# A change to a kernel

A Trainium2 kernel in Tile for eight cores. Each change is traced through the code before it is run; then its result is given, and at the end why.

## The reference

~~~python
import jax, jax.numpy as jnp
from jax import lax
import numpy as np
D_MODEL = 1024
BATCH = 1
SEQ = 1024
DEPTH = 1
CHUNK = 128
GM_GROUPS = 8
GM_WIDTH = 512
GM_GROUP_DIM = GM_WIDTH // GM_GROUPS
N_HEADS = 8
N_KV_HEADS = 2
HEAD_DIM = 64
Q_PER_KV = N_HEADS // N_KV_HEADS
Q_WIDTH = N_HEADS * HEAD_DIM
KV_WIDTH = N_KV_HEADS * HEAD_DIM
WINDOW = 128
BLOCK = 128
N_BRANCH = 2
D_FF = ((-(-8 * D_MODEL // 3) + 255) // 256) * 256
IN_WIDTH = 2 * GM_WIDTH + Q_WIDTH + 2 * KV_WIDTH + N_BRANCH * D_MODEL
N_MOD = 6
EPS = 1e-6
NEG_INF = -1e30
kernel_name = "hybrid_gmlp_swa_alibi_adaln_encoder"
def rmsnorm(x, gain):
    xf = x.astype(jnp.float32)
    y = xf * lax.rsqrt(jnp.mean(xf * xf, axis=-1, keepdims=True) + EPS)
    return (y * gain.astype(jnp.float32)).astype(x.dtype)
def alibi_slopes():
    h = jnp.arange(1, N_HEADS + 1, dtype=jnp.float32)
    return jnp.exp2(-8.0 * h / N_HEADS)
def gmlp_branch(u, v, v_gain, w_s, b_s):
    b, s, _ = u.shape
    u = jax.nn.gelu(u)
    v = rmsnorm(jax.nn.gelu(v), v_gain)
    v = v.reshape(b, s // CHUNK, CHUNK, GM_GROUPS, GM_GROUP_DIM)
    mixed = jnp.einsum('gts,bnsgc->bntgc', w_s, v) + b_s.T[None, None, :, :, None]
    return u * mixed.reshape(b, s, GM_WIDTH)
def window_attention_branch(q, k, v, q_gain, k_gain, sink):
    b, s, _ = q.shape
    nb = s // BLOCK
    q = rmsnorm(q.reshape(b, s, N_HEADS, HEAD_DIM), q_gain)
    k = rmsnorm(k.reshape(b, s, N_KV_HEADS, HEAD_DIM), k_gain)
    v = v.reshape(b, s, N_KV_HEADS, HEAD_DIM)
    qb = q.reshape(b, nb, BLOCK, N_KV_HEADS, Q_PER_KV, HEAD_DIM)
    def band(t):
        tp = jnp.pad(t, ((0, 0), (BLOCK, BLOCK), (0, 0), (0, 0)))
        tp = tp.reshape(b, nb + 2, BLOCK, N_KV_HEADS, HEAD_DIM)
        return jnp.concatenate([tp[:, :-2], tp[:, 1:-1], tp[:, 2:]], axis=2)
    kb, vb = band(k), band(v)
    logits = jnp.einsum('bnqkgd,bnskd->bnkgqs', qb, kb).astype(jnp.float32) * (HEAD_DIM ** -0.5)
    qi = jnp.arange(BLOCK)[:, None]
    kj = jnp.arange(3 * BLOCK)[None, :]
    dist = jnp.abs(kj - BLOCK - qi)
    kpos = jnp.arange(nb)[:, None] * BLOCK - BLOCK + jnp.arange(3 * BLOCK)[None, :]
    valid = (dist <= WINDOW)[None] & ((kpos >= 0) & (kpos < s))[:, None, :]
    slopes = alibi_slopes().reshape(N_KV_HEADS, Q_PER_KV)
    bias = -slopes[:, :, None, None] * dist.astype(jnp.float32)[None, None]
    logits = jnp.where(valid[None, :, None, None], logits + bias[None, None], NEG_INF)
    sink_logit = jnp.broadcast_to(
        sink.astype(jnp.float32).reshape(1, 1, N_KV_HEADS, Q_PER_KV, 1, 1),
        logits.shape[:-1] + (1,))
    probs = jax.nn.softmax(jnp.concatenate([logits, sink_logit], axis=-1), axis=-1)[..., :-1]
    out = jnp.einsum('bnkgqs,bnskd->bnqkgd', probs.astype(vb.dtype), vb)
    return out.reshape(b, s, Q_WIDTH)
def hybrid_layer(x, c, w_ada, b_ada, norm1_g, w_in, gm_v_g, gm_w_s, gm_b_s,
                 q_norm_g, k_norm_g, attn_sink, w_a, w_b, w_o, norm2_g,
                 w_ffn_in, w_ffn_out):
    mod = jax.nn.silu(c) @ w_ada + b_ada
    sh1, sc1, gt1, sh2, sc2, gt2 = jnp.split(mod[:, None, :], N_MOD, axis=-1)
    h = rmsnorm(x, norm1_g) * (1.0 + sc1) + sh1
    z = h @ w_in
    cuts = np.cumsum([GM_WIDTH, GM_WIDTH, Q_WIDTH, KV_WIDTH, KV_WIDTH, D_MODEL]).tolist()
    u, v, q, k, va, gate_a, gate_b = jnp.split(z, cuts, axis=-1)
    a_out = gmlp_branch(u, v, gm_v_g, gm_w_s, gm_b_s) @ w_a
    b_out = window_attention_branch(q, k, va, q_norm_g, k_norm_g, attn_sink) @ w_b
    merged = jax.nn.sigmoid(gate_a) * a_out + jax.nn.sigmoid(gate_b) * b_out
    x = x + gt1 * (merged @ w_o)
    h2 = rmsnorm(x, norm2_g) * (1.0 + sc2) + sh2
    f_gate, f_up = jnp.split(h2 @ w_ffn_in, 2, axis=-1)
    x = x + gt2 * ((jax.nn.silu(f_gate) * f_up) @ w_ffn_out)
    return x
def setup_float32(seed: int = 0) -> dict:
    key = jax.random.key(0)
    ks = jax.random.split(key, 20)
    f32 = jnp.float32
    def nrm(k, shape, scale):
        return jax.random.normal(k, shape, f32) * scale
    def gain(k, shape):
        return 1.0 + 0.02 * jax.random.normal(k, shape, f32)
    L, D = DEPTH, D_MODEL
    return {
        "x": nrm(ks[0], (BATCH, SEQ, D), 1.0),
        "c": nrm(ks[1], (BATCH, D), 1.0),
        "w_ada": nrm(ks[2], (L, D, N_MOD * D), 0.5 * D ** -0.5),
        "b_ada": nrm(ks[3], (L, N_MOD * D), 0.02),
        "norm1_g": gain(ks[4], (L, D)),
        "w_in": nrm(ks[5], (L, D, IN_WIDTH), D ** -0.5),
        "gm_v_g": gain(ks[6], (L, GM_WIDTH)),
        "gm_w_s": nrm(ks[7], (L, GM_GROUPS, CHUNK, CHUNK), CHUNK ** -0.5),
        "gm_b_s": gain(ks[8], (L, GM_GROUPS, CHUNK)),
        "q_norm_g": gain(ks[9], (L, HEAD_DIM)),
        "k_norm_g": gain(ks[10], (L, HEAD_DIM)),
        "attn_sink": nrm(ks[11], (L, N_HEADS), 0.5),
        "w_a": nrm(ks[12], (L, GM_WIDTH, D), GM_WIDTH ** -0.5),
        "w_b": nrm(ks[13], (L, Q_WIDTH, D), Q_WIDTH ** -0.5),
        "w_o": nrm(ks[14], (L, D, D), D ** -0.5),
        "norm2_g": gain(ks[15], (L, D)),
        "w_ffn_in": nrm(ks[16], (L, D, 2 * D_FF), D ** -0.5),
        "w_ffn_out": nrm(ks[17], (L, D_FF, D), D_FF ** -0.5),
    }
def reference_float32(x, c, w_ada, b_ada, norm1_g, w_in, gm_v_g, gm_w_s, gm_b_s,
              q_norm_g, k_norm_g, attn_sink, w_a, w_b, w_o, norm2_g,
              w_ffn_in, w_ffn_out):
    for l in range(DEPTH):
        x = hybrid_layer(x, c, w_ada[l], b_ada[l], norm1_g[l], w_in[l], gm_v_g[l],
                         gm_w_s[l], gm_b_s[l], q_norm_g[l], k_norm_g[l], attn_sink[l],
                         w_a[l], w_b[l], w_o[l], norm2_g[l], w_ffn_in[l], w_ffn_out[l])
    return x
_drawn_inputs = setup_float32
def setup_float32(seed=0):
    import zlib
    import numpy as np
    out = dict(_drawn_inputs(seed))
    spreads = {}
    factors = {'b_ada': 2.792,
     'norm1_g': 8.0,
     'gm_v_g': 8.0,
     'gm_b_s': 8.0,
     'q_norm_g': 8.0,
     'k_norm_g': 8.0,
     'attn_sink': 8.0,
     'norm2_g': 8.0}
    for name, (base, spread) in spreads.items():
        noise = np.random.default_rng([zlib.crc32(name.encode()), seed]).standard_normal(out[name].shape)
        drawn = base * np.exp(spread * noise) if base else spread * noise
        out[name] = __import__('jax').numpy.asarray(drawn.astype(out[name].dtype))
    for name, factor in factors.items():
        out[name] = (out[name] * factor).astype(out[name].dtype)
    return out
def setup_inputs():
    return {k: jnp.asarray(v).astype(jnp.bfloat16) for k, v in setup_float32(0).items()}
def reference(**inputs):
    out = reference_float32(**{k: v.astype(jnp.float32) for k, v in inputs.items()})
    return jax.tree.map(lambda v: v.astype(jnp.bfloat16), out)
~~~

## The kernel

This version passes the check below.

~~~python
import numpy as np
import ml_dtypes
import concourse.bass as bass
import concourse.tile as tile
from concourse import mybir
from concourse.masks import make_identity
from concourse.replica_groups import logical_to_physical_core_id as l2p
from concourse.libnrt import get_dma_mask_from_physical, CoreAddress
F32 = mybir.dt.float32
BF = mybir.dt.bfloat16
ALU = mybir.AluOpType
AF = mybir.ActivationFunctionType
ET = mybir.EngineType
MUL, ADD, MIN, POW = ALU.mult, ALU.add, ALU.min, ALU.pow
EPS = 1e-6
NFT = 11
PIECES = ((0, 0, 2), (0, 2, 2), (1, 0, 1), (1, 1, 1), (1, 2, 1), (1, 3, 1))
def input_shard_spec():
    return {
        "x": (None, ("core_a", "core_b"), None),
        "c": (None, ("core_a", "core_b", "hbm")),
        "w_ada": (None, ("core_a", "core_b", "hbm"), None),
        "gm_v_g": (None, "hbm"),
        "gm_w_s": (None, "hbm", None, None),
        "gm_b_s": (None, "hbm", None),
        "attn_sink": (None, "hbm"),
        "w_a": (None, None, "hbm"),
        "w_b": (None, None, "hbm"),
        "w_o": (None, "hbm", None),
        "w_ffn_out": (None, "hbm", None),
    }
def route(arm, dst_rank):
    base = arm.logical - arm.logical % 8
    to = l2p(base + dst_rank, arm.node_id_4)
    a = CoreAddress.from_physical(to)
    return dict(pid=a.pnc, routing_id=a.rid, dma_engine_mask=get_dma_mask_from_physical(arm.pa.phys, to))
def bias_table():
    tab = np.zeros((8, 128, 768), np.float32)
    for b in range(8):
        p0 = b - b % 2
        sc = 1.0 if b % 2 == 0 else 1.0 / 16
        q = np.arange(128)[:, None]
        s = np.arange(128)[None, :]
        for i in range(2):
            for kk in range(3):
                kb, qb = p0 - 1 + i + kk, p0 + i
                dist = np.abs(kb * 128 + s - qb * 128 - q)
                ok = (dist <= 128) & (0 <= kb < 8)
                tab[b, :, i * 384 + kk * 128:i * 384 + kk * 128 + 128] = np.where(ok, dist * sc, 1e30)
    return tab.reshape(1024, 768).astype(ml_dtypes.bfloat16)
def kernel(tc, ins, outs):
    nc = tc.nc
    V, S, G, PE, SP = nc.vector, nc.scalar, nc.gpsimd, nc.tensor, nc.sync
    out = outs[0]
    tab = nc.inline_tensor(bias_table(), name="bias_base")
    g2d = nc.dram_tensor("g2d", [1024], F32)
    loads = []
    def after(d, other):
        tc.add_manual_dep(d.ins, other.ins.name, mybir.DependencyInfo(mybir.DependencyClass.Sync, mybir.DependencyReason.DATA), reason="queue depth")
    def load(dst, src, depth=3, dep=None):
        d = SP.dma_start(out=dst, in_=src)
        if dep is not None:
            after(d, dep)
        elif depth and len(loads) >= depth:
            after(d, loads[-depth])
        loads.append(d)
        return d
    def small(dst, src):
        SP.dma_start(out=dst, in_=src)
    with tc.sbuf_pool(name="sb", bufs=1) as sb, tc.sbuf_pool(name="wk", bufs=2) as wk, \
            tc.psum_pool(name="ps", bufs=8) as pp, \
            tc.manual_schedule(engines={ET.PE, ET.DVE, ET.Activation, ET.Pool, ET.SP}):
        def T(name, shape, dt=BF, on=None):
            return sb.tile(shape, dt, name=name, tag=on or name)
        def bank(shape, dt=F32):
            return pp.tile(shape, dt, name="bank", tag="bank")
        cs = T("cs", [128, 1]); ada1 = T("ada1", [128, 2048]); ada2 = T("ada2", [128, 4096])
        xs = T("xs", [128, 2, 1024])
        wqkv = T("wqkv", [128, 8, 384]); wv = T("wv", [128, 8, 256]); wu = T("wu", [128, 8, 256])
        wga = T("wga", [128, 8, 512]); wgb = T("wgb", [128, 8, 512])
        ws = T("ws", [128, 4, 128]); wsT = T("wsT", [128, 4, 128])
        base = T("base", [128, 768]); bias = T("bias", [128, 4, 768])
        wa = T("wa", [128, 4, 512]); wb = T("wb", [128, 4, 512]); wo = T("wo", [128, 4, 1024])
        wfi = [T(f"wfi{c}", [128, 2, 8, 512]) for c in range(2)]
        wfos = []
        pack = T("pack", [64, 128]); packq = T("packq", [2, 128]); sink = T("sink", [128, 4]); vgain = T("vgain", [128, 256])
        bsb = T("bsb", [128, 2, 128])
        all1 = T("all1", [128, 8, 16], F32); all2 = T("all2", [128, 8, 32], F32)
        kv = T("kv", [128, 4, 192])
        svx = T("svx", [128, 2], F32); svr = T("svr", [128, 2], F32)
        ina = T("ina", [128, 2, 2, 128]); inb = T("inb", [128, 2, 2, 128])
        inar = T("inar", [128, 2, 2, 128]); inbr = T("inbr", [128, 2, 2, 128])
        prx = T("prx", [128, 2, 8, 128])
        erx = T("erx", [128, 2, 512])
        gat = [T(f"gat{q}", [128, 4, n, 2, 128]) for q, (blk, g0, n) in enumerate(PIECES)]
        xT = T("xT", [128, 2, 8, 128]); hT = T("hT", [128, 8, 256])
        w_ada = ins["w_ada"][0]
        small(ada1[:, 0:1024], w_ada[:, 0:1024])
        small(cs[:], ins["c"][0, :].unsqueeze(1))
        small(ada1[:, 1024:2048], w_ada[:, 1024:2048])
        nhalf = T("nhalf", [128, 12], F32)
        V.memset(nhalf[:], -0.5)
        tiny = T("tiny", [128, 1], F32)
        S.activation(tiny[:], nhalf[:, 0:1], AF.Gelu_apprx_tanh)
        row = lambda nm: ins[nm][0, :].rearrange("(k p) -> k p", p=128)
        G.dma_start(out=pack[0:48, :], in_=row("b_ada"))
        for i in range(2):
            SP.dma_start(out=xs[:, i, :], in_=ins["x"][0, i * 128:i * 128 + 128, :])
        pid = SP.partition_id()
        h = pid % 2
        w_in = ins["w_in"][0].rearrange("(k p) n -> p k n", p=128)
        load(wqkv[:, 0:2, 0:256], w_in[:, 0:2, bass.ds(1024 + h * 256, 256)], depth=0)
        def load_kv(k0, dep=None):
            for j in (0, 1):
                load(wqkv[:, k0:k0 + 4, 256 + j * 64:320 + j * 64], w_in[:, k0:k0 + 4, bass.ds(1536 + j * 128 + h * 64, 64)], depth=0, dep=dep)
        warm = T("warm", [128, 512])
        V.memset(warm[:], 0.0)
        ones = T("ones", [128, 1])
        V.memset(ones[:], 1.0)
        oneb = T("oneb", [128, 128])
        V.memset(oneb[:], 1.0)
        idf = T("idf", [128, 128], F32); idb = T("idb", [128, 128])
        make_identity(nc, idf[:])
        G.dma_start(out=pack[56:64, :], in_=row("norm2_g"))
        after(S.dma_start(out=pack[48:56, :], in_=row("norm1_g")), V.tensor_copy(idb[:], idf[:]))
        wt = bank([128, 512])
        def heat(n, dst=None):
            for _ in range(n):
                PE.matmul(dst or wt[:], warm[:, 0:128], warm[:, 0:384] if dst else warm[:], start=True, stop=True)
        hq = PE.partition_id() % 2
        hd = V.partition_id() % 2
        heat(4)
        with tc.collective(replica_groups=[list(range(8))], sems=24,
                           shared_outs=[t[:] for t in (all1, all2, svr, inar, inbr, prx, erx, *gat)] + [kv[:, 0, :], kv[:, 3, :]]) as cc:
            sem = list(cc.sems)
            hp = G.partition_id() % 2
            nsem = [0]
            def newsem():
                nsem[0] += 1
                return sem[nsem[0] - 1]
            def p2p(*pairs, wait=True):
                ss = [newsem()] * len(pairs)
                for arm in tc.SwitchCoreId([ET.Pool], n=128):
                    for (dst, src), s in zip(pairs, ss):
                        cc.remote_dma(dst, src, remote_sem=s, **route(arm, arm.logical % 8 ^ 1))
                def got():
                    cc.wait_inc(ss[0], 16 * len(pairs), acquire=[dst for dst, _ in pairs])
                return got() if wait else got
            def hops(arm, src_rank):
                return bin(get_dma_mask_from_physical(l2p(arm.logical - arm.logical % 8 + src_rank, arm.node_id_4), arm.pa.phys)).count("1")
            th = T("th", [128, 1], F32); thc = T("thc", [128, 1], F32); cb = T("cb", [128, 1])
            S.activation(th[:], cs[:], AF.Tanh, scale=0.5)
            V.tensor_scalar(thc[:], th[:], 0.5, 0.5, MUL, ADD)
            V.tensor_tensor(cb[:], thc[:], cs[:], MUL)
            xh = T("xh", [128, 2, 1024])
            ss = T("ssx", [128, 2, 2], F32); sm = T("smx", [128, 2], F32); rs = T("rsx", [128, 2], F32)
            def sumsq(i):
                S.activation(xh[:, i, 0:512], xs[:, i, 0:512], AF.Square, scale=1.0 / 32, accum_out=ss[:, i, 0:1])
                V.tensor_tensor_reduce(xh[:, i, 512:1024], xs[:, i, 512:1024], xs[:, i, 512:1024], 1.0 / 1024, EPS, MUL, ADD, accum_out=ss[:, i, 1:2])
            def rstd(i):
                V.tensor_tensor(sm[:, i:i + 1], ss[:, i, 0:1], ss[:, i, 1:2], ADD)
                G.tensor_tensor(rs[:, i:i + 1], sm[:, i:i + 1], nhalf[:, 0:1], POW)
            xr = [bank([128, 8, 128], BF) for _ in range(2)]
            xp = bank([128, 8, 128], BF)
            xq = [bank([128, 3, 128]) for _ in range(3)]
            dgx = T("dgx", [128, 128])
            def xtrans(dst, src, i):
                for k in range(8):
                    PE.transpose(dst[:, k, :], src[:, i, k * 128:k * 128 + 128], idb[:])
            def gemv(w, n, m=None):
                m = m or bank([128, n])
                for j in range(n):
                    PE.matmul(m[:, j:j + 1], w[:, j * 128:j * 128 + 128], cb[:], start=True, stop=True)
                return m
            def spread(m, every, n, name):
                part = T("gm" + name, [128, n], F32)
                d = V.tensor_copy(part[:], m[:])
                sm_ = newsem()
                inc = cc.remote_dma_broadcast_einops(every[:], part[:], remote_sem=sm_, repeat="R p f -> S p R f")
                return d, lambda: cc.wait_inc(sm_, inc, acquire=[every[:]])
            def gather_mod(every, n, bias_, name):
                t = T("md" + name, [128, n], F32)
                V.tensor_reduce(t[:], every[:].rearrange("p r f -> p f r"), mybir.AxisListType.X, ADD)
                V.tensor_tensor(t[:], t[:], bias_, ADD)
                return t
            m1 = gemv(ada1, 16, wt[:, 0:16])
            sent1, got1 = spread(m1, all1, 16, "1")
            sumsq(0)
            heat(2, xq[0][:])
            xtrans(xr[0], xs, 0)
            pk = wt[:, 64:128]
            PE.matmul(pk, pack[:], idb[0:64, 0:64], start=True, stop=True)
            rstd(0)
            sumsq(1)
            xtrans(xr[1], xs, 1)
            heat(2, xq[0][:])
            vec = T("vec", [128, 64], F32)
            rstd(1)
            V.tensor_scalar(xh[:, 0, 0:512], xs[:, 0, 0:512], rs[:, 0:1], None, MUL)
            V.tensor_copy(vec[:], pk)
            heat(2)
            S.activation(xh[:, 0, 512:1024], xs[:, 0, 512:1024], AF.Copy, scale=rs[:, 0:1])
            xtrans(xp, xh, 0)
            got1()
            for i, nm in enumerate(("q_norm_g", "k_norm_g")):
                G.dma_start(out=packq[i:i + 1, :].rearrange("p (d n) -> p d n", d=2), in_=ins[nm][0:1, :].unsqueeze(1).to_broadcast([1, 2, 64]))
            G.dma_start(out=sink[:], in_=ins["attn_sink"][0, :].partition_broadcast(128))
            load(wqkv[:, 2:4, 0:256], w_in[:, 2:4, bass.ds(1024 + h * 256, 256)], dep=sent1)
            load_kv(0)
            load(wqkv[:, 4:8, 0:256], w_in[:, 4:8, bass.ds(1024 + h * 256, 256)], depth=0)
            load_kv(4)
            load(wv[:, 0:4, :], w_in[:, 0:4, bass.ds(512 + h * 256, 256)], depth=0)
            load(base[:], tab[bass.ds(pid * 128, 128), :], depth=0)
            load(wv[:, 4:8, :], w_in[:, 4:8, bass.ds(512 + h * 256, 256)], depth=5)
            load(wu[:, 0:4, :], w_in[:, 0:4, bass.ds(h * 256, 256)], depth=5)
            load(wu[:, 4:8, :], w_in[:, 4:8, bass.ds(h * 256, 256)], depth=5)
            smalls = []
            smalls.append((vgain[:], ins["gm_v_g"][0, :].partition_broadcast(128)))
            for par in (0, 1):
                smalls.append((bsb[par * 64:par * 64 + 64, :, :], ins["gm_b_s"][0].rearrange("(gp par) t -> par gp t", par=2)[par].partition_broadcast(64)))
            for w, col in ((wga, 1792), (wgb, 2816)):
                for k0 in (0, 2, 4, 6):
                    load(w[:, k0:k0 + 2, :], w_in[:, k0:k0 + 2, bass.ds(col + h * 512, 512)], depth=4 if w is wga else 3)
                    if smalls and w is wgb:
                        small(*smalls.pop(0))
                if w is wga:
                    load(ws[:], ins["gm_w_s"][0].rearrange("g t s -> t g s"))
            for k in range(0, 4096, 1024):
                load(ada2[:, k:k + 1024], w_ada[:, 2048 + k:3072 + k])
            for w, nm in ((wa, "w_a"), (wb, "w_b")):
                r = ins[nm][0]
                load(w[:, 0:2, :], r[bass.ds(h * 256, 256), :].rearrange("(k p) n -> p k n", p=128))
                load(w[:, 2:4, :], r[bass.ds(256 - h * 256, 256), :].rearrange("(k p) n -> p k n", p=128))
            for k in range(4):
                load(wo[:, k, :], ins["w_o"][0, k * 128:k * 128 + 128, :])
            w_fi = ins["w_ffn_in"][0].rearrange("(k p) n -> p k n", p=128)
            fi = lambda gu, c: w_fi[:, :, bass.ds(h * 1408 + gu * 2816 + c * 512, 512 if c < 2 else 384)]
            def load_fi(c):
                for k0 in (0, 2, 4, 6):
                    for gu in (0, 1):
                        load(wfi[c][:, gu, k0:k0 + 2, :], fi(gu, c)[:, k0:k0 + 2, :])
            def load_fi2():
                for gu, on in enumerate(("ada2", "wqkv")):
                    w = T(f"wfi2{gu}", [128, 8, 384], on=on)
                    wfi2.append(w)
                    for k0, k1 in ((0, 3), (3, 6), (6, 8)):
                        load(w[:, k0:k1, :], fi(gu, 2)[:, k0:k1, :])
            wfi2 = []
            def load_fo():
                places = ((0, 2, "xs"), (2, 2, "xh"), (4, 2, "ada1"), (6, 2, "wv"), (8, 2, "wu"), (10, 1, "hT"))
                for half in range(2):
                    if half:
                        for side, off in ((0, h), (1, 1 - h)):
                            small(gt2[:, side, :, :].unsqueeze(1), g2d[:].rearrange("(g hh c) -> hh g c", hh=2, c=128)[bass.ds(off, 1)].partition_broadcast(128))
                    for i, (f0, nf, on) in enumerate(places):
                        if half == 0:
                            w = T(f"wfo{f0}", [128, 2, nf, 512], on=on)
                            wfos.extend((w, f) for f in range(nf))
                        w = wfos[f0][0]
                        src = ins["w_ffn_out"][0, f0 * 128:(f0 + nf) * 128, half * 512:half * 512 + 512]
                        load(w[:, half, :, :], src.rearrange("(f p) n -> p f n", p=128))
            load_fi(0)
            load_fi(1)
            md1 = gather_mod(all1, 16, vec[:, 0:16], "1")
            V.tensor_scalar(dgx[:], idb[:], rs[:, 1:2], None, MUL)
            sh1 = md1[:, 0:8]
            a1 = T("a1", [128, 8], F32)
            V.scalar_tensor_tensor(a1[:], md1[:, 8:16], 1.0, vec[:, 48:56], ADD, MUL)
            for k in range(8):
                PE.matmul(xq[k // 3][:, k % 3, :], xs[:, 1, k * 128:k * 128 + 128], dgx[:], start=True, stop=True)
            for i, k in [(0, k) for k in range(8)] + [(1, 6), (1, 7)]:
                src = xp[:, k, :] if i == 0 else xq[2][:, k - 6, :]
                V.tensor_scalar(hT[:, k, i * 128:i * 128 + 128], src, a1[:, k:k + 1], sh1[:, k:k + 1], MUL, ADD)
            for k in range(6):
                S.activation(hT[:, k, 128:256], xq[k // 3][:, k % 3, :], AF.Identity, bias=sh1[:, k:k + 1], scale=a1[:, k:k + 1])
            S.activation(xT[:, 0, :, :], xr[0][:], AF.Copy)
            A = [bank([128, 384]) for _ in range(2)]
            VP = bank([128, 2, 256])
            def z_mm(out_, k, i, w):
                PE.matmul(out_, hT[:, k, i * 128:i * 128 + 128], w, start=k == 0, stop=k == 7)
            for k, i in [(0, 0), (1, 0)] + [(k + 2 * (1 - i), i) for k in range(6) for i in (1, 0)] + [(6, 1), (7, 1)]:
                z_mm(A[i][:], k, i, wqkv[:, k, :])
            uT = T("uT", [128, 2, 256])
            up = bank([128, 2, 256])
            qk = T("qk", [128, 2, 6, 64])
            ssk = T("ssk", [128, 2], F32); rk = T("rk", [128, 2], F32)
            ssq = T("ssq", [128, 2, 4], F32); rq = T("rq", [128, 2, 4], F32)
            gv = T("gv", [128, 2, 256]); vh = T("vh", [128, 2, 256])
            sqk = wk.tile([128, 2, 64], F32, name="sqk", bufs=1)
            sqq = [wk.tile([128, 4, 64], F32, name="sqq") for _ in range(2)]
            for i in range(2):
                S.activation(sqk[:, i, :], A[i][:, 256:320], AF.Square, scale=0.125, accum_out=ssk[:, i:i + 1])
            for i in range(2):
                S.activation(sqq[i][:], A[i][:, 0:256], AF.Square, scale=0.125)
            for i in range(2):
                S.activation(kv[:, 1 + i, 128:192], A[i][:, 320:384], AF.Copy)
            for j in range(4):
                V.tensor_scalar(bias[:, j, :], base[:], 2.0 ** -(j + 1), None, MUL)
            l2 = T("l2", [128, 4, 385], F32)
            gqk = T("gqk", [128, 1], F32)
            pkq = bank([128, 2], BF)
            PE.transpose(pkq[:], packq[:], idb[0:2, 0:2])
            vecq = T("vecq", [128, 2], F32)
            V.tensor_copy(vecq[:], pkq[:])
            V.scalar_tensor_tensor(gqk[:], vecq[:, 0:1], -0.125, vecq[:, 1:2], MUL, MUL)
            V.tensor_scalar(ssk[:], ssk[:], EPS, None, ADD)
            G.tensor_tensor(rk[:], ssk[:], nhalf[:, 0:2], POW)
            nsink = T("nsink", [128, 4], F32)
            V.tensor_scalar(nsink[:], sink[:], -1.0, None, MUL)
            for i in range(2):
                V.tensor_reduce(ssq[:, i, :], sqq[i][:], mybir.AxisListType.X, ADD)
            V.tensor_scalar(qk[:, 0, 4:6, :], A[0][:, 256:320].unsqueeze(1).to_broadcast([128, 2, 64]), rk[:, 0:1], None, MUL)
            V.tensor_scalar(ssq[:], ssq[:], EPS, None, ADD)
            V.tensor_scalar(qk[:, 1, 4:6, :], A[1][:, 256:320].unsqueeze(1).to_broadcast([128, 2, 64]), rk[:, 1:2], None, MUL)
            for i in range(2):
                G.tensor_tensor(rq[:, i, :], ssq[:, i, :], nhalf[:, 0:4], POW)
            for j in range(4):
                V.tensor_copy(l2[:, j, 384:385], nsink[:, j:j + 1])
            S.activation(xT[:, 1, :, :], xr[1][:], AF.Copy)
            tk = bank([128, 2, 128], BF)
            for i in range(2):
                for k in range(8):
                    if (i, k) == (1, 7):
                        for i2 in range(2):
                            PE.transpose(tk[:, i2, :], qk[:, i2, 4:6, :].rearrange("p a b -> p (a b)"), idb[:])
                    z_mm(VP[:, i, :], k, i, wv[:, k, :])
            def u_mm(t, k):
                PE.matmul(up[:, t, :], wu[:, k, t * 128:t * 128 + 128], hT[:, k, :], start=k == 0, stop=k == 7)
            V.tensor_copy(kv[:, 1:3, 0:128], tk[:])
            sh = newsem()
            for arm in tc.SwitchCoreId([ET.Pool], n=128):
                r = arm.logical % 8
                cc.remote_dma(kv[:, 3, :], kv[:, 1, :], remote_sem=sh, **route(arm, (r + 6) % 8))
                cc.remote_dma(kv[:, 0, :], kv[:, 2, :], remote_sem=sh, **route(arm, (r + 2) % 8))
                cc.wait_inc(sh, hops(arm, (r + 6) % 8) + hops(arm, (r + 2) % 8), acquire=[kv[:, 0, :], kv[:, 3, :]])
            S.activation(gv[:], VP[:], AF.Gelu_apprx_tanh)
            def vss(i):
                V.tensor_tensor_reduce(vh[:, i, :], gv[:, i, :], gv[:, i, :], 1.0, 0.0, MUL, ADD, accum_out=svx[:, i:i + 1])
            qT = T("qT", [128, 2, 2, 128])
            tq = bank([128, 2, 2, 128], BF)
            def qmul(i):
                V.tensor_tensor(qk[:, i, 0:4, :], A[i][:, 0:256].rearrange("p (a b) -> p a b", b=64), rq[:, i, :].unsqueeze(2).to_broadcast([128, 4, 64]), MUL)
            def qtrans(i):
                for hh in range(2):
                    PE.transpose(tq[:, i, hh, :], qk[:, i, 2 * hh:2 * hh + 2, :].rearrange("p a b -> p (a b)"), idb[:])
            def qevac(i):
                V.tensor_scalar(qT[:, i, :, :], tq[:, i, :, :], gqk[:, 0:1], None, MUL)
            qmul(0)
            for t in range(2):
                for k in range(8):
                    if (t, k) == (1, 4):
                        qtrans(0)
                    u_mm(t, k)
            vss(0)
            qevac(0)
            vss(1)
            got_sv = p2p((svr[:], svx[:]), wait=False)
            qmul(1)
            S.activation(uT[:], up[:], AF.Gelu_apprx_tanh)
            S.activation(tiny[:], nhalf[:, 0:1], AF.Exp)
            got_sv()
            tg = [T("tga", [128, 2, 4, 128]), T("tgb", [128, 2, 4, 128])]
            def gate_mm(s, blk, gp=None, ts=range(4)):
                w = (wga, wgb)[s]
                gp = gp or bank([128, 4, 128])
                for t in ts:
                    for k in range(8):
                        PE.matmul(gp[:, t, :], w[:, k, t * 128:t * 128 + 128], hT[:, k, blk * 128:blk * 128 + 128], start=k == 0, stop=k == 7)
                return gp
            def gate(s, blk, gp=None, t0=0):
                S.activation(tg[s][:, blk, t0:4, :], (gp or gate_mm(s, blk))[:, t0:4, :], AF.Tanh, scale=0.5)
            svt = T("svt", [128, 2], F32); rv = T("rv", [128, 2], F32)
            pr = T("pr", [128, 2, 4, 385])
            mn = T("mn", [128, 2, 4], F32); den = T("den", [128, 2, 4], F32); rd = T("rd", [128, 2, 4], F32)
            pT = T("pT", [128, 2, 3, 4, 128])
            Ls = {}
            def logit(i, j):
                L = bank([128, 384])
                p0 = (j % 2) * 64
                PE.matmul(L[:], qT[p0:p0 + 64, i, j // 2, :], kv[p0:p0 + 64, i:i + 3, 0:128], start=True, stop=True)
                Ls[i, j] = L
            def smax(i, j):
                V.tensor_tensor_reduce(l2[:, j, 0:384], Ls[i, j][:], bias[:, j, i * 384:i * 384 + 384], 1.0, nsink[:, j:j + 1], ADD, MIN, accum_out=mn[:, i, j:j + 1])
                S.activation(pr[:, i, j, :], l2[:, j, :], AF.Exp, bias=mn[:, i, j:j + 1], scale=-1.0, accum_out=den[:, i, j:j + 1])
            def sdiv(i, j):
                V.reciprocal(rd[:, i, j:j + 1], den[:, i, j:j + 1])
                V.tensor_scalar(pr[:, i, j, 0:384], pr[:, i, j, 0:384], rd[:, i, j:j + 1], None, MUL)
            def ptrans(i):
                tps = []
                for hh in range(2):
                    tp = bank([128, 2, 3, 128], BF)
                    for jj in range(2):
                        for kb in range(3):
                            PE.transpose(tp[:, jj, kb, :], pr[:, i, 2 * hh + jj, kb * 128:kb * 128 + 128], idb[:])
                    tps.append(tp)
                return tps
            def pevac(i, hh, tps, eng):
                dst = pT[:, i, :, 2 * hh:2 * hh + 2, :].rearrange("p k j q -> p j k q")
                if eng is V:
                    V.tensor_copy(dst, tps[hh][:])
                else:
                    S.activation(dst, tps[hh][:], AF.Copy)
            def av_mm(i):
                O = bank([128, 2, 128])
                for par in range(2):
                    for kb in range(3):
                        PE.matmul(O[par * 64:par * 64 + 64, :, :], kv[:, i + kb, 128:192], pT[:, i, kb, par::2, :], start=kb == 0, stop=kb == 2)
                return O
            def av_send(i, O):
                V.tensor_copy(inb[:, i, :, :], O[:])
                return p2p((inbr[:, i, :, :], inb[:, i, :, :]), wait=False)
            ma = T("ma", [128, 2, 4, 128])
            mT = T("mT", [128, 2, 4, 128])
            def merge_mm(s, blk, t0, n):
                w, own, rcv = ((wa, ina, inar), (wb, inb, inbr))[s]
                ab = bank([128, n, 128])
                for t in range(n):
                    for k in range(4):
                        rhs = own[:, blk, k, :] if k < 2 else rcv[:, blk, k - 2, :]
                        PE.matmul(ab[:, t, :], w[:, k, (t0 + t) * 128:(t0 + t + 1) * 128], rhs, start=k == 0, stop=k == 3)
                return ab
            def merge_v(s, blk, t0, n, ab):
                dst = (ma, mT)[s][:, blk, t0:t0 + n, :]
                V.scalar_tensor_tensor(dst, tg[s][:, blk, t0:t0 + n, :], 1.0, ab[:], ADD, MUL)
                if s == 1:
                    V.tensor_tensor(dst, dst, ma[:, blk, t0:t0 + n, :], ADD)
            def merge(s, blk):
                n = 4 if s == 0 else 2
                for t0 in range(0, 4, n):
                    merge_v(s, blk, t0, n, merge_mm(s, blk, t0, n))
            gp00 = gate_mm(0, 0, ts=(0,))
            for j in range(4):
                logit(0, j)
            qtrans(1)
            smax(0, 0)
            qevac(1)
            gate(0, 0, gate_mm(0, 0, gp00, (1, 2, 3)))
            wsp = bank([128, 4, 128], BF)
            for g in range(4):
                PE.transpose(wsp[:, g, :], ws[:, g, :], idb[:])
            S.activation(wsT[:], wsp[:], AF.Copy)
            logit(1, 0)
            logit(1, 1)
            gp01 = gate_mm(0, 1)
            smax(0, 1)
            V.tensor_tensor(svt[:], svr[:], svx[:], ADD)
            V.tensor_scalar(svt[:], svt[:], 1.0 / 512, EPS, MUL, ADD)
            G.tensor_tensor(rv[:], svt[:], nhalf[:, 0:2], POW)
            smax(0, 2)
            for i in range(2):
                V.scalar_tensor_tensor(vh[:, i, :], gv[:, i, :], rv[:, i:i + 1], vgain[:], MUL, MUL)
            M = bank([128, 2, 2, 128])
            for i in range(2):
                for g in range(4):
                    PE.matmul(M[(g % 2) * 64:(g % 2) * 64 + 64, i, g // 2, :], vh[:, i, g * 64:g * 64 + 64], wsT[:, g, :], start=True, stop=True)
            logit(1, 2)
            logit(1, 3)
            sdiv(0, 0)
            smax(0, 3)
            mix = wk.tile([128, 2, 2, 128], F32, name="mix", bufs=1)
            V.tensor_tensor(mix[:, 1, :, :], M[:, 1, :, :], bsb[:], ADD)
            S.activation(mix[:, 0, :, :], M[:, 0, :, :], AF.Copy)
            G.tensor_tensor(mix[:, 0, :, :], mix[:, 0, :, :], bsb[:], ADD)
            G.tensor_tensor(ina[:, 0, :, :], mix[:, 0, :, :], uT[:, :, 0:128], MUL)
            sdiv(0, 1)
            V.tensor_tensor(ina[:, 1, :, :], mix[:, 1, :, :], uT[:, :, 128:256], MUL)
            got_ina = p2p((inar[:], ina[:]), wait=False)
            gate(0, 1, gp01)
            gp10 = gate_mm(1, 0)
            smax(1, 0)
            sdiv(0, 2)
            sdiv(0, 3)
            smax(1, 1)
            gate(1, 0, gp10)
            tps = ptrans(0)
            m2 = gemv(ada2, 32)
            sdiv(1, 0)
            pevac(0, 0, tps, V)
            pevac(0, 1, tps, S)
            smax(1, 2)
            _, got2 = spread(m2, all2, 32, "2")
            got_ina()
            sdiv(1, 1)
            gp11 = gate_mm(1, 1, ts=(0, 1))
            smax(1, 3)
            O = av_mm(0)
            got_b0 = av_send(0, O)
            S.activation(tg[1][:, 1, 0:2, :], gp11[:, 0:2, :], AF.Tanh, scale=0.5)
            sdiv(1, 2)
            got2()
            sdiv(1, 3)
            merge(0, 0)
            tps = ptrans(1)
            pevac(1, 0, tps, V)
            pevac(1, 1, tps, S)
            merge(0, 1)
            got_b0()
            merge_v(1, 0, 0, 2, merge_mm(1, 0, 0, 2))
            O = av_mm(1)
            got_b1 = av_send(1, O)
            merge_v(1, 0, 2, 2, merge_mm(1, 0, 2, 2))
            got_b1()
            md2 = gather_mod(all2, 32, vec[:, 16:48], "2")
            gt1h = T("gt1h", [128, 8], F32); a2 = T("a2", [128, 8], F32)
            sh2 = md2[:, 8:16]
            V.tensor_scalar(gt1h[:], md2[:, 0:8], 0.5, None, MUL)
            V.scalar_tensor_tensor(a2[:], md2[:, 16:24], 1.0, vec[:, 56:64], ADD, MUL)
            gt2 = T("gt2", [128, 2, 4, 128], F32, on="l2")
            load_fi2()
            SP.dma_start(out=g2d[:].rearrange("(d p) -> p d", p=128), in_=md2[:, 24:32])
            load_fo()
            ptx = T("ptx", [128, 2, 8, 128])
            x1 = T("x1", [128, 2, 8, 128], on="wga")
            xa = T("xa", [128, 2, 8, 129], on="pr")
            hx = T("hx", [128, 2, 8, 129], on="pT")
            x1b = T("x1b", [128, 2, 4, 128])
            V.tensor_copy(xa[:, 0, :, 128], sh2)
            V.tensor_copy(hx[:, 0, :, 128], sh2)
            def wout(blk):
                po = [bank([128, 4, 128]) for _ in range(2)]
                for k0 in (0, 2):
                    for half in range(2):
                        for d in range(4):
                            for k in (k0, k0 + 1):
                                PE.matmul(po[half][:, d, :], wo[:, k, (half * 4 + d) * 128:(half * 4 + d + 1) * 128], mT[:, blk, k, :], start=k == 0 and d == 0, stop=k == 3 and d == 3)
                return po
            def wpost(blk, po):
                V.tensor_tensor(ptx[:, blk, 0:4, :], po[0][:], gt1h[:, 0:4].unsqueeze(2).to_broadcast([128, 4, 128]), MUL)
                for d in range(4, 8):
                    S.activation(ptx[:, blk, d, :], po[1][:, d - 4, :], AF.Copy, scale=gt1h[:, d:d + 1])
                p2p(*[(prx[:, blk, hf * 4:hf * 4 + 4, :], ptx[:, blk, hf * 4:hf * 4 + 4, :]) for hf in range(2)])
            rst = [T(f"rst{b}", [128, 128], F32) for b in range(2)]
            sq1s = []
            lo, hi = slice(0, 4), slice(4, 8)
            def xadd(blk, sl):
                V.tensor_tensor(x1[:, blk, sl, :], ptx[:, blk, sl, :], xT[:, blk, sl, :], ADD)
            def xsum(blk, sl):
                V.tensor_tensor(x1[:, blk, sl, :], x1[:, blk, sl, :], prx[:, blk, sl, :], ADD)
            def xa_s(blk):
                for d in range(4, 8):
                    S.activation(xa[:, blk, d, 0:128], x1[:, blk, d, :], AF.Copy, scale=a2[:, d:d + 1])
            def xa_v(blk):
                for d in range(4):
                    V.tensor_scalar(xa[:, blk, d, 0:128], x1[:, blk, d, :], a2[:, d:d + 1], None, MUL)
            def square(blk):
                sq1 = wk.tile([128, 8, 128], BF, name="sq1")
                sq1s.append(sq1)
                if blk == 0:
                    V.tensor_tensor(sq1[:, lo, :], x1[:, blk, lo, :], x1[:, blk, lo, :], MUL)
                    S.activation(sq1[:, hi, :], x1[:, blk, hi, :], AF.Square)
                else:
                    S.activation(sq1[:], x1[:, blk, :, :], AF.Square)
            def own_cols(blk):
                G.tensor_copy(x1b[:, blk, :, :].unsqueeze(1), x1[:, blk, :, :].rearrange("p (g hh) t -> p hh g t", hh=2)[:, bass.ds(hp, 1), :, :])
            def stats(blk):
                st = bank([128, 1])
                for d in range(8):
                    PE.matmul(st[:], sq1s[blk][:, d, :], ones[:], start=d == 0, stop=d == 7)
                ms = wk.tile([128, 1], F32, name="ms2"); r2 = wk.tile([128, 1], F32, name="r2")
                V.tensor_scalar(ms[:], st[:], 1.0 / 1024, EPS, MUL, ADD)
                G.tensor_tensor(r2[:], ms[:], nhalf[:, 0:1], POW)
                return r2
            def spread_rows(blk, r2):
                dg = wk.tile([128, 128], BF, name="dg")
                V.tensor_scalar(dg[:], idb[:], r2[:, 0:1], None, MUL)
                rp = bank([128, 128])
                PE.matmul(rp[:], oneb[:], dg[:], start=True, stop=True)
                return rp
            def norm(blk, sl):
                V.tensor_tensor(hx[:, blk, sl, 0:128], xa[:, blk, sl, 0:128], rst[blk][:].unsqueeze(1).to_broadcast([128, 4, 128]), MUL)
            act = T("act", [128, 2, NFT, 128], on="bias")
            def ffn_in(blk, p, raw=False):
                n = 129 - blk
                gu = bank([128, 2, n])
                for s in range(2):
                    w = wfi[p // 4][:, s, :, :] if p < 8 else wfi2[s]
                    for k in range(8):
                        PE.matmul(gu[:, s, :], w[:, k, (p % 4) * 128:(p % 4) * 128 + 128], (xa if raw else hx)[:, blk, k, 0:n], start=k == 0, stop=k == 7)
                return gu
            shift = T("shift", [128, NFT, 2], F32)
            todo = []
            def finish(keep=0):
                while len(todo) > keep:
                    blk, p, u, bu, sg = todo.pop(0)
                    V.scalar_tensor_tensor(act[:, blk, p, :], u, bu, sg[:], ADD, MUL)
            def ffn_act(blk, p, gu, raw=False):
                sg = wk.tile([128, 128], F32, name="sg", bufs=4)
                if blk == 0:
                    V.tensor_copy(shift[:, p, :].unsqueeze(2), gu[:, :, 128:129])
                g, u = gu[:, 0, 0:128], gu[:, 1, 0:128]
                if raw:
                    gr = wk.tile([128, 2, 128], F32, name="gr", bufs=3)
                    V.tensor_tensor(gr[:], gu[:, :, 0:128], rst[blk][:].unsqueeze(1).to_broadcast([128, 2, 128]), MUL)
                    g, u = gr[:, 0, :], gr[:, 1, :]
                S.activation(sg[:], g, AF.Silu, bias=shift[:, p, 0:1])
                todo.append((blk, p, u, shift[:, p, 1:2], sg))
                finish(1)
            def residual(blk):
                tx = bank([128, 4, 128], BF)
                for d in range(4):
                    PE.transpose(tx[:, d, :], x1b[:, blk, d, :], idb[:])
                S.activation(x1t[:, blk, :], tx[:].rearrange("p a b -> p (a b)"), AF.Copy)
            def mm(blk, g0, n, other, op=None):
                side = 1 - hq if other else hq
                op = op or bank([128, n * 128])
                for f in range(NFT):
                    w, j = wfos[f]
                    cols = w[:, g0 // 2, j, :].rearrange("p (g hh c) -> p hh g c", g=2, hh=2)[:, bass.ds(side, 1), g0 % 2:g0 % 2 + n, :]
                    PE.matmul(op[:], act[:, blk, f, :], cols, start=f == 0, stop=f == NFT - 1)
                return op
            def ffn_out_other(blk, later=False):
                sends = []
                for g0 in (0, 2):
                    op = mm(blk, g0, 2, True)
                    sl = slice(g0 * 128, g0 * 128 + 256)
                    last = V.tensor_tensor(etx[:, blk, sl], op[:], gt2[:, 1, g0:g0 + 2, :].rearrange("p g c -> p (g c)"), MUL)
                    pair = erx[:, blk, sl], etx[:, blk, sl]
                    if later:
                        sends.append((newsem(), *pair))
                        cc.wait_inc(sends[-1][0], 16, acquire=[pair[0]])
                    else:
                        p2p(pair)
                return last, sends
            wso = [T("wso0", [128, 2, NFT, 128], on="wgb"), T("wso1", [128, 2, NFT, 128], on="wo")]
            def prescale(eng, side, g, f0):
                w = wfos[f0][0]
                nf = min(2, NFT - f0)
                cols = w[:, g // 2, :, :].rearrange("p f (g hh c) -> p hh g f c", g=2, hh=2)[:, bass.ds(side, 1), g % 2, :, :]
                eng.tensor_tensor(wso[g // 2][:, g % 2, f0:f0 + nf, :].unsqueeze(1), cols, gt2[:, 0, g, :].unsqueeze(1).unsqueeze(1).to_broadcast([128, 1, nf, 128]), MUL)
            def ffn_out_own(blk, sends=()):
                mine = [(q, newsem(), g0, n) for q, (b, g0, n) in enumerate(PIECES) if b == blk]
                ops = [bank([128, n * 128]) for q, s, g0, n in mine]
                if blk == 0:
                    for op, (q, s, g0, n) in zip(ops, mine):
                        mm(blk, g0, n, False, op)
                else:
                    for op, (q, s, g0, n) in zip(ops, mine):
                        for f in range(NFT):
                            PE.matmul(op[:], act[:, blk, f, :], wso[g0 // 2][:, g0 % 2, f, :], start=f == 0, stop=f == NFT - 1)
                bs = wk.tile([128, 4, 128], F32, name="bs", bufs=1)
                wide = lambda ap, g0, n: ap[:, g0 * 128:(g0 + n) * 128].rearrange("p (g c) -> p g c", c=128)
                def rest(g0, n):
                    V.tensor_tensor(bs[:, g0:g0 + n, :], wide(erx[:, blk, :], g0, n), wide(x1t[:, blk, :], g0, n), ADD)
                def scale(i):
                    q, s, g0, n = mine[i]
                    tm = wk.tile([128, 2, 128], F32, name="tm")
                    V.tensor_tensor(tm[:, 0:n, :], wide(ops[i], 0, n), gt2[:, 0, g0:g0 + n, :], MUL)
                    return lambda: V.tensor_tensor(gat[q][:, 0, :, 0, :], tm[:, 0:n, :], bs[:, g0:g0 + n, :], ADD)
                if blk == 0:
                    for i in range(2):
                        rest(i * 2, 2)
                        scale(i)()
                else:
                    for q, s, g0, n in mine:
                        if g0 % 2 == 0:
                            rest(g0, 1)
                            rest(g0 + 1, 1)
                        V.tensor_tensor(gat[q][:, 0, :, 0, :], wide(ops[g0], 0, n), bs[:, g0:g0 + n, :], ADD)
                for arm in tc.SwitchCoreId([ET.Pool], n=128):
                    r = arm.logical % 8
                    for s, dst, src in sends:
                        cc.remote_dma(dst, src, remote_sem=s, **route(arm, r ^ 1))
                    for q, s, g0, n in mine:
                        if r:
                            for j in range(n):
                                cc.remote_dma(gat[q][:, r // 2, j, r % 2, :], gat[q][:, 0, j, 0, :], remote_sem=s, **route(arm, 0))
                        else:
                            cc.wait_inc(s, n * sum(hops(arm, o) for o in range(1, 8)), acquire=[gat[q][:]])
                return mine
            def store(mine, dep=None):
                for q, s, g0, n in mine:
                    rows = out[0].rearrange("(a b p) c -> b p a c", b=2, p=128)[PIECES[q][0]]
                    for j in range(n):
                        for r0, r1 in ((0, 4),) if q else ((0, 2), (2, 4)):
                            d = SP.dma_start(out=rows[:, r0:r1, (g0 + j) * 256:(g0 + j + 1) * 256], in_=gat[q][:, r0:r1, j, :, :].rearrange("p a hh c -> p a (hh c)"), cond=pid < 1)
                            if dep is not None:
                                after(d, dep)
            wpost(0, wout(0))
            merge_v(1, 1, 0, 2, merge_mm(1, 1, 0, 2))
            xadd(0, lo)
            gate(1, 1, gate_mm(1, 1, gp11, (2, 3)), 2)
            S.activation(tiny[:], nhalf[:, 0:1], AF.Silu)
            xadd(0, hi)
            merge_v(1, 1, 2, 2, merge_mm(1, 1, 2, 2))
            xsum(0, hi)
            xa_s(0)
            xsum(0, lo)
            xa_v(0)
            wpost(1, wout(1))
            own_cols(0)
            x1t = T("x1t", [128, 2, 512], on="tga")
            etx = T("etx", [128, 2, 512], on="tgb")
            xadd(1, lo)
            square(0)
            raw = {}
            for p in (0, 1):
                raw[0, p] = ffn_in(0, p, True)
            r2 = stats(0)
            xadd(1, hi)
            raw[0, 2] = ffn_in(0, 2, True)
            raw[0, 3] = ffn_in(0, 3, True)
            rp = spread_rows(0, r2)
            xsum(1, hi)
            xa_s(1)
            S.activation(rst[0][:], rp[:], AF.Copy)
            xsum(1, lo)
            xa_v(1)
            square(1)
            residual(0)
            own_cols(1)
            for p in (0, 1):
                raw[1, p] = ffn_in(1, p, True)
            for p in (0, 1, 2):
                ffn_act(0, p, raw[0, p], True)
            r2 = stats(1)
            norm(0, lo)
            raw[1, 2] = ffn_in(1, 2, True)
            raw[1, 3] = ffn_in(1, 3, True)
            rp = spread_rows(1, r2)
            S.activation(rst[1][:], rp[:], AF.Copy)
            norm(0, hi)
            ffn_act(0, 3, raw[0, 3], True)
            for p in range(4):
                ffn_act(1, p, raw[1, p], True)
                ffn_act(0, p + 4, ffn_in(0, p + 4))
                if p == 1:
                    norm(1, lo)
                    norm(1, hi)
            for p in range(4, 8):
                ffn_act(1, p, ffn_in(1, p))
            residual(1)
            for g in range(3):
                for f0 in range(0, NFT, 2):
                    prescale(G, hp, g, f0)
            for p in range(8, NFT):
                ffn_act(0, p, ffn_in(0, p))
                if p > 8:
                    prescale(V, hd, 3, p * 2 - 18)
            gu = ffn_in(1, 8)
            finish()
            ffn_out_other(0)
            ffn_act(1, 8, gu)
            prescale(V, hd, 3, 4)
            mine = ffn_out_own(0)
            store(mine[:1])
            prescale(V, hd, 3, 6)
            prescale(V, hd, 3, 8)
            for p in range(9, NFT):
                ffn_act(1, p, ffn_in(1, p))
                if p == 9:
                    prescale(V, hd, 3, 10)
            finish()
            last, sends = ffn_out_other(1, True)
            store(mine[1:], last)
            store(ffn_out_own(1, sends))
~~~

## The check

Each version is built for the chip and then run in the instruction-level simulator with its race detector on. The run must end, and the outputs must be finite and agree with the reference within bounds. A version can fail by a data race, a semaphore race, a deadlock, NaN or inf, wrong values, a read of memory that it has not written, or a refusal by the build. The simulator fills memory that was never written with NaN and refuses most reads of bytes that still belong to an earlier tile. Tile gives a tile its slot at its first write; tiles of one tag take their slots in the order in which the code first writes them, while other ready work may be reordered; a deadlock over slots is found when the kernel is built. The race detector takes semaphore waits and drains, with what follows from them, as order. Queue order serves between TensorE's matmuls and transposes, except in the row-tile case below; on another engine it does not order a compute instruction's write after an earlier compute instruction's read, whatever the distance. It also counts as data races, when nothing orders them, two engines on one PSUM bank and 32-partition quadrant, reads included; two matmuls from different row tiles of one tiling mode into one bank and quadrant; and two Pool instructions in which different Q7 cores both read or both write the same 16 partitions, the cores being counted from each operand's start partition. A wait on an engine's compute instruction covers its earlier compute instructions. Most reads of SBUF or PSUM bytes last written under another tensor's name are refused, padding included.

## Change 1, to the kernel above

~~~diff
--- before.py
+++ after.py
@@ -104,10 +104,10 @@
         S.activation(tiny[:], nhalf[:, 0:1], AF.Gelu_apprx_tanh)
         row = lambda nm: ins[nm][0, :].rearrange("(k p) -> k p", p=128)
         G.dma_start(out=pack[0:48, :], in_=row("b_ada"))
-        for i in range(2):
-            SP.dma_start(out=xs[:, i, :], in_=ins["x"][0, i * 128:i * 128 + 128, :])
+        small(xs[:, 0, :], ins["x"][0, 0:128, :])
         pid = SP.partition_id()
         h = pid % 2
+        small(xs[:, 1, :], ins["x"][0, 128:256, :])
         w_in = ins["w_in"][0].rearrange("(k p) n -> p k n", p=128)
         load(wqkv[:, 0:2, 0:256], w_in[:, 0:2, bass.ds(1024 + h * 256, 256)], depth=0)
         def load_kv(k0, dep=None):
@@ -181,6 +181,8 @@
             def gather_mod(every, n, bias_, name):
                 t = T("md" + name, [128, n], F32)
                 V.tensor_reduce(t[:], every[:].rearrange("p r f -> p f r"), mybir.AxisListType.X, ADD)
+                if name == "1":
+                    V.tensor_copy(vec[:], pk)
                 V.tensor_tensor(t[:], t[:], bias_, ADD)
                 return t
             m1 = gemv(ada1, 16, wt[:, 0:16])
@@ -196,10 +198,9 @@
             heat(2, xq[0][:])
             vec = T("vec", [128, 64], F32)
             rstd(1)
-            V.tensor_scalar(xh[:, 0, 0:512], xs[:, 0, 0:512], rs[:, 0:1], None, MUL)
-            V.tensor_copy(vec[:], pk)
-            heat(2)
-            S.activation(xh[:, 0, 512:1024], xs[:, 0, 512:1024], AF.Copy, scale=rs[:, 0:1])
+            V.tensor_scalar(xh[:, 0, 0:640], xs[:, 0, 0:640], rs[:, 0:1], None, MUL)
+            heat(1)
+            S.activation(xh[:, 0, 640:1024], xs[:, 0, 640:1024], AF.Copy, scale=rs[:, 0:1])
             xtrans(xp, xh, 0)
             got1()
             for i, nm in enumerate(("q_norm_g", "k_norm_g")):
~~~

### Trace

1. The hunks, in order.
Hunk 1: the two-trip loop loading `xs` becomes two `small` calls, with the `SP.partition_id()` lines between them.
Hunk 2: `gather_mod` gains `V.tensor_copy(vec[:], pk)` when `name == "1"`; this reads PSUM bank `wt`, columns 64 to 127, and writes `vec` [128, 64] F32.
Hunk 3: the earlier copy of `pk` into `vec` is removed, `heat(2)` becomes `heat(1)`, and the Vector/Scalar split of `xh[:, 0, :]` moves from column 512 to 640.

2. Hunk 1: are both halves of `xs` still filled before use?
`small(xs[:, 0, :], ins["x"][0, 0:128, :])` loads rows 0..127 and the second call rows 128..255, exactly the old trips i=0 and i=1. `small` is `SP.dma_start(out=dst, in_=src)`, so neither call enters `loads` and the depth indices of `load` do not shift.
The register lines only compute `pid` and `h`; neither x load uses them, and the first user, the `wqkv` load, still follows. Nothing changes here beyond SP issue order.

3. Hunk 3, the split at 640. Scratch use of `xh` comes first: `sumsq(0)` has Scalar write `xh[:, 0, 0:512]` and Vector write `xh[:, 0, 512:1024]`.
Then Vector writes 0:640 from `xs[:, 0, 0:640]`, and Scalar writes 640:1024 from `xs[:, 0, 640:1024]`. Together that is 640 + 384 = 1024 columns, without gap or overlap.
Is the cross-engine overwrite ordered? Vector's 0:512 overlaps Scalar's scratch, and Scalar's 640:1024 overlaps Vector's scratch. Both are overlaps on one tile and get a tracked dependency; moreover both scalings read `rs[:, 0:1]`, which depends on both `sumsq(0)` accumulators. `xtrans(xp, xh, 0)` then reads k=0 (0:128), k=4 (512:640, now Vector's) and k=7 (896:1024, Scalar's), each after its writer.
The operands stay legal: SBUF in, SBUF out, and a [128, 1] F32 scalar. The split is sound.

4. Hunk 2, names. `gather_mod` is nested in `kernel`, and `vec` and `pk` are locals assigned before the first call, `md1 = gather_mod(all1, 16, vec[:, 0:16], "1")`. The argument `vec[:, 0:16]` is only a view when the call is made; the write to `vec` inside precedes the add that reads it.
Later readers, `vec[:, 48:56]` for `a1`, `vec[:, 16:48]` for `md2` and `vec[:, 56:64]` for `a2`, all come after. So `vec` is written in time. What remains is what `pk` holds at the new read.

5. Contents of bank `wt` by hand. The allocation is `wt = bank([128, 512])`: 512 × 4 = 2048 bytes per partition, one whole bank.
TensorE writes in program order are:
(a) `heat(4)`: four matmuls into `wt[:]`.
(b) `gemv(ada1, 16, wt[:, 0:16])`: columns 0..15, read by `spread` into `gm1`.
(c) `PE.matmul(pk, pack[:], idb[0:64, 0:64], start=True, stop=True)` with `pk = wt[:, 64:128]`: columns 64..127 receive the transposed `b_ada`, `norm1_g` and `norm2_g`.
(d) `heat(2, xq[0][:])`: this has a `dst`, so it goes to another bank.
(e) the retained `heat(1)`, with no `dst`.
For (e), the body is `PE.matmul(dst or wt[:], warm[:, 0:128], warm[:, 0:384] if dst else warm[:], start=True, stop=True)`. With `dst` None the output is `wt[:]`, all 512 columns; the stationary operand has 128 columns, so all 128 output partitions are written.

6. Does that matmul destroy `pk`? `warm` is set by `V.memset(warm[:], 0.0)`, so the product is 0 everywhere. `start=True` clears the bank's written bits and overwrites rather than adds; the Trainium skill's PSUM page says a matmul opening a group overwrites its output elements.
Columns 64..127 therefore become 0.0 on every partition.
Before the change, the copy into `vec` stood ahead of `heat(2)`, so the values had left the bank. Now the only copy is inside `gather_mod`, called after `got1()`, after `heat(1)` and after the load lines up to `load_fi(1)`.

7. Could the copy run before `heat(1)` anyway? PE, DVE and the other engines are under `tc.manual_schedule`, and the copy reads bytes whose last traced writer is the heat matmul. Tile tracks that read-after-write and makes Vector wait for it. Within TensorE, the skill states that matmuls start and complete in program order, so (c) lands before (e).
The read is therefore ordered, with neither a race nor a bank conflict, and it returns zeros on every schedule.

8. Slots and deadlock. `wt` now lives until the copy. The live banks are `wt`, `xr` two, `xp` one and `xq` three: seven of eight. `A[0]` takes the eighth; `A[1]`, whose first write comes later, needs one released.
`wt` is released by a Vector copy that waits on TensorE's `heat(1)` and stands in Vector's queue behind earlier work; none of that waits on `A[1]`. `got1()` waits on broadcasts sent before it. No cycle forms.
The copy itself is fp32 PSUM to fp32 SBUF on Vector, which is legal, and the bytes were written under the name of `wt`.

9. Follow the zeros. `vec` = 0 throughout. `md1` loses `b_ada`. `a1 = (md1[:, 8:16] + 1.0) * vec[:, 48:56]` = 0, so `hT` becomes `sh1` alone and carries no information about x.
`md2` loses its bias and `a2 = (…+1) * 0` = 0, so `xa[:, blk, d, 0:128]` = 0 and the feed-forward sees only `sh2` through `shift`.
The true `norm1_g` and `norm2_g` are about 8, so both branches differ grossly.
Are NaNs possible? `sh1` is still the nonzero summed gemv, the norms add EPS, the softmax subtracts its extremum, and `rst` comes from the real x1. Everything stays finite.

10. Weighing. Hunk 1 and the 640 split close. The moved read of `pk` meets a bank that `heat(1)` has refilled with zeros, and this is certain on every schedule, since the dependency tracking itself enforces that order. No race, hang, unwritten read or refusal is met earlier. The forecast is a run that ends with finite outputs far from the reference, because the modulation biases and both norm gains read as zero.

Verdict before the run: it gives wrong values (chance of passing: 3 in 100).

### Result

The version gave wrong values.

~~~text
AssertionError: relative error 9.986531e-01 > 2e-2
assert 0.9986530709516078 < 0.02
~~~

## Trying a fix

Steps 5, 6 and 9 found it: relative error 0.99865 against 0.02 is `heat(1)` zeroing `pk` before `gather_mod` copies it. The warm-up needs a destination other than `wt`; `xq[0]`, already used so by `heat(2, xq[0][:])`, keeps the late copy and the single warm matmul.

~~~diff
--- before.py
+++ after.py
@@ -200,5 +200,5 @@
             rstd(1)
             V.tensor_scalar(xh[:, 0, 0:640], xs[:, 0, 0:640], rs[:, 0:1], None, MUL)
-            heat(1)
+            heat(1, xq[0][:])
             S.activation(xh[:, 0, 640:1024], xs[:, 0, 640:1024], AF.Copy, scale=rs[:, 0:1])
             xtrans(xp, xh, 0)
~~~

After the `pk` matmul nothing else writes `wt`, so the copy gets the packed vectors. The warm matmul takes 384 columns of `xq[0]`, which is already live, has no reader yet and is wholly rewritten later with `start=True` on the same engine. The bank count stays at seven before `A[0]`, and `wt` is freed by a Vector copy that waits for nothing behind `A[1]`. A hidden fault in the moved copy is the small remaining risk. Chance of passing: 95 in 100.

The patched version passed the check.

The run confirms that redirecting the warm-up cures the fault without adding order; the patched version was not run on a chip. It gives up 128 of the 512 columns that this warm-up streams, and nothing of the late copy or the 640 split. Putting the copy back ahead of `heat(1)` would also mend it, at the cost of the late copy. No run tested the `small` calls or the split alone.

## Why change 1 failed

The deciding rule comes from the code's order and the Trainium skill's PSUM page: a `first_mm` matmul overwrites its output elements, so a later read finds only the newer product. Before the change, `V.tensor_copy(vec[:], pk)` was traced ahead of `heat(2)`, so the warm-up's write into `wt` had to wait for that read. A chip would compute the same zeros, so it is harmed too.

The trace in hindsight. The forecast was right, and by the true cause. Steps 5 and 6 decided it, and step 7 closed the escape that the copy might run earlier.

In step 8, `got1()` does not itself wait: by default the call only declares the count, and the later reads of `all1` wait for it. The finding that no cycle forms stands: the `z_mm` order, as (k, i), begins (0, 0), (1, 0), (0, 1), so `A[0]` takes the eighth bank and `A[1]` follows. The first result settled the doubt about deadlock and NaN, since the run ended with a finite error. The patched version passed with the copy still inside `gather_mod`, which shows that its late place was harmless once the warm-up left `wt` alone.

To carry over. When the evacuation of a PSUM slice is moved later, list every write that covers any of the slice's bytes in between, including warm-up matmuls whose output nobody reads and which default to the whole tile.
